# A change to a kernel

A Trainium2 kernel in raw Bass for eight cores. Each change is traced through the code before it is run; then its result is given, and at the end why.

## The inputs

From the reference program:

~~~python
D_MODEL = 1024
BATCH = 1
SEQ = 512
DEPTH = 2
N_MIXERS = 2
HEAD_DIM = 64
N_HEADS = D_MODEL // HEAD_DIM
DILATED_GROUPS = ((128, 1), (512, 4), (2048, 16))
N_GROUPS = len(DILATED_GROUPS)
ROPE_THETA = 500000.0
ROPE_DIM = HEAD_DIM // 4
BLK = 64
CONV_WIDTH = 3
FFN_HIDDEN = -(-8 * D_MODEL // (3 * 256)) * 256
NORM_EPS = 1e-6
NEG_INF = -1e30
kernel_name = "hybrid_dilated_attn_shortconv_adaln_encoder"
_drawn_inputs = setup_inputs
def setup_inputs(seed: int = 0) -> dict:
    key = jax.random.key(seed)
    ks = jax.random.split(key, 16)
    D, F = D_MODEL, FFN_HIDDEN
    n_a = (DEPTH + N_MIXERS - 1) // N_MIXERS
    n_b = DEPTH // N_MIXERS
    nrm = lambda k, shape, fan: jax.random.normal(k, shape, jnp.float32) * (fan ** -0.5)
    return {
        "x": jax.random.normal(ks[0], (BATCH, SEQ, D), jnp.float32),
        "c": jax.random.normal(ks[1], (BATCH, D), jnp.float32),
        "attn_w_qkv": nrm(ks[2], (n_a, D, N_GROUPS * 3 * D), D),
        "attn_w_o": nrm(ks[3], (n_a, D, D), D),
        "conv_w_in": nrm(ks[4], (n_b, D, 3 * D), D),
        "conv_w": nrm(ks[5], (n_b, CONV_WIDTH, D), CONV_WIDTH),
        "conv_w_out": nrm(ks[6], (n_b, D, D), D),
        "ada_w": nrm(ks[7], (DEPTH, D, 6 * D), D),
        "ada_b": 0.02 * jax.random.normal(ks[8], (DEPTH, 6 * D), jnp.float32),
        "norm_mix_g": 1.0 + 0.02 * jax.random.normal(ks[9], (DEPTH, D), jnp.float32),
        "norm_ffn_g": 1.0 + 0.02 * jax.random.normal(ks[10], (DEPTH, D), jnp.float32),
        "ffn_w_in": nrm(ks[11], (DEPTH, D, 2 * F), D),
        "ffn_w_out": nrm(ks[12], (DEPTH, F, D), F),
        "final_g": 1.0 + 0.02 * jax.random.normal(ks[13], (D,), jnp.float32),
    }
def setup_inputs(seed=0):
    import zlib
    import numpy as np
    out = dict(_drawn_inputs(seed))
    spreads = {}
    factors = {'norm_ffn_g': 2.885, 'norm_mix_g': 3.16, 'final_g': 2.779}
    for name, (base, spread) in spreads.items():
        noise = np.random.default_rng([zlib.crc32(name.encode()), seed]).standard_normal(out[name].shape)
        drawn = base * np.exp(spread * noise) if base else spread * noise
        out[name] = __import__('jax').numpy.asarray(drawn.astype(out[name].dtype))
    for name, factor in factors.items():
        out[name] = (out[name] * factor).astype(out[name].dtype)
    return out
~~~

## The kernel

This version passes the check below. Parts that the changes do not touch are left out, as marked.

~~~python
from contextlib import ExitStack
import numpy as np
import concourse.bass as bass
from concourse import mybir
F32 = mybir.dt.float32
F32R = mybir.dt.float32r
ALU = mybir.AluOpType
ACT = mybir.ActivationFunctionType
AXIS = mybir.AxisListType
P = 128
CORES = 8
D = 1024
S = 512
KT = D // P
F = 2816
FT = F // P
DH = 64
HEADS = D // DH
GROUPS = 3
EPS = 1e-6
SCALE = DH ** -0.5
NEG = -1e30
OWN = S // CORES
T = OWN + 2
REACH = 64
DILATION = (1, 4, 16)
GROUP_ORDER = (1, 2, 0)
CLASSES = 4
PER = S // CLASSES
ROWS = P // CLASSES
FROM, NQ = 16, 17
TQ = CLASSES * NQ
W0 = CLASSES * 49
CHUNK0 = W0 // 2
LEFT = CLASSES * FROM + 1
NEAR = W0 // CLASSES
AS = slice(FROM, FROM + NQ)
KLEN = {1: S, 2: S, 0: W0}
KCOL = {1: 0, 2: S, 0: 2 * S}
KEYS = 2 * S + W0
SCOL = {1: 0, 2: PER, 0: 2 * PER}
SCORES = 2 * PER + W0
QUARTERS = 4
QF = D // QUARTERS
SLAB = KT * QF
HALF = D // 2
QHEADS = HEADS // QUARTERS
RING, MORE = 7, 13
HI = 2
ARING = 5
HEAD_SLOTS = (2, 3, 4, 5)
JOBS = 12
FIRST_JOBS = 2
JOB_VEC = (1, 0, 2, 3, 4, 5, 7, 6, 8, 9, 10, 11)
QUERIES = (("Q", 1), ("Q", 2), ("Q", 0))
VALUE_SLABS = (("V", 1), ("V", 2))
QUARTER_SLABS = (("Q", 1), ("K", 0), ("Q", 2), ("Q", 0), ("V", 0), ("K", 1), ("K", 2))
QUARTER_SLABS_LAST = (("Q", 1), ("K", 1), ("Q", 2), ("K", 0), ("Q", 0), ("K", 2))
TILES = (("Q", 1, 0), ("K", 0, 0), ("Q", 2, 0), ("K", 0, 1), ("Q", 0, 0), ("V", 0, 0),
         *(("K", g, part) for g in (1, 2) for part in (0, 1)))
TILES_LAST = (("Q", 1, 0), ("K", 1, 0), ("Q", 2, 0), ("K", 0, 0), ("Q", 0, 0), ("K", 2, 0),
              *(("K", g, 1) for g in (1, 0, 2)), ("V", 0, 0))
NT = len(TILES)
def qkv_stream():
    order = []
    for q in range(QUARTERS):
        last = q == QUARTERS - 1
        order += [(what, g, q) for what, g in (QUARTER_SLABS_LAST if last else QUARTER_SLABS)]
        if q:
            order += [(what, g, q - 1) for what, g in VALUE_SLABS]
        if last:
            order += [(what, g, q) for what, g in (("V", 0), *VALUE_SLABS)]
    return order
STREAM = qkv_stream()
SLAB_OF = {slab: n for n, slab in enumerate(STREAM)}
QKV_SLABS = len(STREAM)
ALL_TILES = TILES * (QUARTERS - 1) + TILES_LAST
QKV_TILES = len(ALL_TILES)
WO = QKV_SLABS
PAIRS = FT // 2
FFN0 = WO + QUARTERS
CONV_IN = FFN0 + 3 * PAIRS
CONV_OUT = CONV_IN + 3 * QUARTERS
FFN1 = CONV_OUT + QUARTERS
SLABS = FFN1 + 3 * PAIRS
FFNS = (FFN0, FFN1)
def ffn_order():
    order = []
    for t in range(PAIRS):
        order += [("gate", t), ("up", t)] + ([("down", t - 1)] if t else [])
    return order + [("down", PAIRS - 1)]
FFN_ORDER = ffn_order()
FFN_AT = {slab: i for i, slab in enumerate(FFN_ORDER)}
SPLIT_SLABS = (("K", 1), ("K", 2))
SPLITS = [n for n in range(QKV_SLABS) if STREAM[n][:2] in SPLIT_SLABS]
SPLIT_NO = {n: i for i, n in enumerate(SPLITS)}
COLUMN_BANKS = 4
DOWN_BANK = 4
NORM_BANK = 6
SBANK, PTBANK, XBANK, OBANK, QBANK = 2, 4, 5, 7, 7
YBANKS = (4, 5, 6)
SH1, SC1, G1, SH2, SC2, G2 = (KT * n for n in range(6))
L1 = 6 * KT
GATES = (G1, G2, L1 + G1, L1 + G2)
SHIFTS = (SH2, L1 + SH1, L1 + SH2)
SCALES = (SC1, SC2, L1 + SC1, L1 + SC2)
ALL_T, OWN_T = slice(0, T), slice(1, OWN + 1)
COLS = (ALL_T, ALL_T, OWN_T, OWN_T)
GROUPS_OF = (QUARTERS, 2, QUARTERS, 2)
BEFORE = (0, 4, 6, 10)
SLOT_CHUNKS = ((0, 0, 0, 0, 0, 2, 1, 1, 1, 1), *((1, 0, 1, 1, 2, 3, 4, 3, 4, 3),) * 2, (1, 0, 1, 3, 2, 3, 3, 3, 4, 0),
               (0, 3, 3, 2, 2))
CHUNKS = [divmod(c, KT) for c in range(JOBS * KT)]
CHUNK_SLOT = [slot for slot, n in enumerate(sum(SLOT_CHUNKS, ())) for _ in range(n)]
CHUNK_LEAD = 4
HEAD_CHUNKS = FIRST_JOBS * KT
SLAB_0_AFTER = HEAD_CHUNKS - 4
assert len(CHUNK_SLOT) + HEAD_CHUNKS == len(CHUNKS)
def tile_slab(j):
    what, g, _ = ALL_TILES[j]
    return SLAB_OF[what, g, j // NT]
def last_tile(n):
    if n >= QKV_SLABS:
        return QKV_TILES + n - QKV_SLABS + 1
    return max(j for j in range(QKV_TILES) if tile_slab(j) == n) + 1
def chunk_buffers():
    slots, before, uses, last, count = [], [], [], {}, {}
    for c in range(JOBS * KT):
        slot = c % (ARING + 2 * len(HEAD_SLOTS)) if c < HEAD_CHUNKS else (c - HEAD_CHUNKS) % ARING
        slots.append(slot)
        before.append(last.get(slot))
        last[slot] = c
        count[slot] = count.get(slot, 0) + 1
        uses.append(count[slot])
    return slots, before, uses
ADA_SLOT, ADA_BEFORE, ADA_USE = chunk_buffers()
def head_chunks(slot):
    own = [ARING + 2 * HEAD_SLOTS.index(slot) + i for i in range(2)]
    return max(c for c in range(HEAD_CHUNKS) if ADA_SLOT[c] in own) + 1
def mix_steps():
    steps = []
    for q in range(QUARTERS - 1):
        steps += [(q, slice(0, 4), k, slice(2 * rp, 2 * rp + 2)) for k in range(KT) for rp in (0, 1)]
    for heads in (slice(0, 2), slice(2, 4)):
        steps += [(QUARTERS - 1, heads, k, slice(0, CLASSES)) for k in range(KT)]
    return steps
MIXES = mix_steps()
MIXES_TO = [max(i for i, step in enumerate(MIXES) if step[0] == q) + 1 for q in range(QUARTERS)]
# ... lines 149 to 160 left out
        for i, slot in enumerate(s):
            at["S"].setdefault(base + slot, []).append(2 * q + i)
        for i, slot in enumerate(t):
            at["T"].setdefault(base + slot, []).append(QHEADS * q + i)
        for slot, n in mixes:
# ... lines 166 to 169 left out
AT = attention_slots()
SLOTS = max(AT["O"]) + 1
def release_time(n):
    if n >= QKV_SLABS:
        return SLOTS + n - QKV_SLABS + 1
    what, g, q = STREAM[n]
    if (what, g) in VALUE_SLABS:
        return min(slot for slot, quarters in AT["O"].items() if q in quarters) + 0.7
    return last_tile(n)
LAST_KEYS = QKV_TILES - 1
MORE_TIMES = (LAST_KEYS,) * 6 + (SLOTS - 1,) * 2 + (SLOTS - 0.3,) * 2 + (SLOTS,) * 3
assert len(MORE_TIMES) == MORE
def raw_buffers():
    free = {k: k - RING for k in range(RING)}
    free |= {RING + i: time for i, time in enumerate(MORE_TIMES)}
    slots, before, uses, times, last = [], [], [], [], {}
    for n in range(SLABS):
        slot = min(free, key=lambda k: (free[k], k))
        slots.append(slot)
        before.append(last.get(slot))
        uses.append(sum(k == slot for k in slots))
        times.append(free[slot])
        last[slot] = n
        free[slot] = release_time(n)
    return slots, before, uses, times
def hi_buffers():
    slots, before, last = {}, {}, {}
    for i, n in enumerate(SPLITS):
        slot = slots[n] = i % HI
        before[n] = last.get(slot)
        last[slot] = n
    return slots, before
RAW_SLOT, RAW_BEFORE, RAW_USE, RAW_TIME = raw_buffers()
HI_SLOT, HI_BEFORE = hi_buffers()
def chunk_time(c):
    before = ADA_BEFORE[c]
    free = CHUNK_SLOT[before - HEAD_CHUNKS] + 1 if before >= HEAD_CHUNKS else 0
    slot = CHUNK_SLOT[c - HEAD_CHUNKS]
    return max(free, slot - CHUNK_LEAD) - (0.5 if slot >= QKV_TILES else 0)
def chunks_before(n):
    return sum(chunk_time(c) < RAW_TIME[n] for c in range(HEAD_CHUNKS, len(CHUNKS)))
SPLIT_AHEAD = ((4, 6),) * (QUARTERS - 1) + ((-1, 3),)
HIGHS_AT = {NT * q + slot: [SPLITS[2 * q + i]] for q in range(QUARTERS) for i, slot in enumerate(SPLIT_AHEAD[q])}
AT["W"] = {QKV_TILES + 1: [WO, WO + 1], QKV_TILES + 2: [WO + 2], QKV_TILES + 3: [WO + 3]}
TURN_QUERIES = TILES.index((*QUERIES[-1], 0)) + 1
def encoder(nc, xT, xown, cb, wstream, adaw, adab, gains, convw, masks, rope, ident, edges, yout):
    with ExitStack() as ctx:
        at = [(nc.sbuf_base + 63) // 64 * 64]
        def sb(name, shape, dt=F32):
            t = nc.alloc_sbuf_tensor_at(name, shape, dt, offset=at[0])
            at[0] += (4 * int(np.prod(shape[1:])) + 63) // 64 * 64
            return t
        def sem(name):
            return ctx.enter_context(nc.semaphore(name))
        ring_at = at[0]
        raw1 = sb("w_raw", [P, RING, SLAB])
        whi1_at = at[0]
        whi1 = sb("w_hi", [P, HI, SLAB], F32R)
        h_at = at[0]
        hh = sb("h_hi", [P, KT, S], F32R)
        hl = sb("h_lo", [P, KT, S], F32R)
        tok_at = at[0]
        htok = sb("h_by_token", [P, CLASSES, D])
        near_at = at[0]
        hwin = sb("h_near", [P, KT, W0])
        k_at = at[0]
        K = sb("keys", [P, 2, KEYS])
        PT = sb("probs_t", [P, CLASSES, 2, QHEADS, NQ])
# ... lines 238 to 267 left out
        warm = sb("table_load", [1, 8])
        nmax = sb("neg_max", [P, 2])
        turn = sb("turn", [P, 2])
        den = sb("denom", [P, 2])
        rden = sb("denom_inv", [P, 2])
        assert at[0] <= nc.sbuf_usable_end, (at[0], nc.sbuf_usable_end)
        at[0] = ring_at
        wlo1 = sb("w_lo", [P, RING, SLAB], F32R)
        raw2 = []
        for i, a in enumerate((h_at, h_at + 4 * SLAB, h_at + 8 * SLAB, h_at + 12 * SLAB, whi1_at, whi1_at + 4 * SLAB,
                               tok_at, tok_at + 4 * SLAB, y_at, y_at + 4 * SLAB,
                               ada_at, ada_at + 4 * SLAB, ada_at + 8 * SLAB)):
            at[0] = a
            raw2.append(sb(f"w_raw_more{i}", [P, SLAB]))
        assert y_at + 8 * SLAB <= rope_at and ada_at + 12 * SLAB <= y_at
        at[0] = y_at
        xall = sb("x_all", [P, KT, S])
        assert at[0] <= rope_at
        at[0] = tok_at
# ... lines 287 to 308 left out
        ps = ctx.enter_context(nc.psum_tensor("ps", [P, 8, 512], F32))
        flat = ps[:, :, :].rearrange("p b n -> p (b n)")
        raw_in = [sem(f"raw_in{i}") for i in range(RING + MORE)]
# ... lines 312 to 332 left out
        hi_ready = sem("hi_ready")
        lo_ready = sem("lo_ready")
        tile_done = sem("tile_done")
# ... lines 336 to 344 left out
        y_done = sem("y_done")
        y_ready = sem("y_ready")
        pv_done = sem("pv_done")
# ... lines 348 to 369 left out
        for j, (what, g, part) in enumerate(ALL_TILES):
            q = j // NT
            if what == "Q":
                bank_of[j] = QBANK
            else:
                bank_of[j] = len(uses) % 2
                bank_read[j] = uses[-2] if len(uses) >= 2 else None
            if what == "K" or (what, g) == QUERIES[-1]:
                rotation[j] = len(rotation) + 1
            if what == "K":
                uses.append((qk_read, rotation[j]))
            elif what == "V":
                uses.append((v_ready, q + 1))
        QK_QUARTER = 1 + 2 * GROUPS
        def keys_ready(pair):
            q, half_ = divmod(pair, 2)
            return max(rotation[j] for j in range(q * NT, q * NT + NT) if ALL_TILES[j][::2] == ("K", half_))
        def hi(n, cols):
            return whi1[:, HI_SLOT[n], cols]
        def lo(n, cols):
            return wlo1[:, RAW_SLOT[n], cols]
        def raw(n, cols):
            i = RAW_SLOT[n]
            return raw1[:, i, cols] if i < RING else raw2[i - RING][:, cols]
        def ada(c):
            i = ADA_SLOT[c]
            if i < ARING:
                return aring[:, i, :]
            slot, a = divmod(i - ARING, 2)
            return raw1[:, HEAD_SLOTS[slot], a * D:a * D + D]
        def by_class(t, m):
            return t.rearrange("p (r m) -> p r m", m=m)
        def split(n):
            return n in SPLIT_NO
        def half(i):
            return slice(DH * i, DH * i + DH)
        def group(i, g):
            n = KT // GROUPS_OF[i]
            return range(n * g, n * g + n)
        def column_bank(n, first):
            return (n - first) % COLUMN_BANKS
        def ffn_slab(layer, what, t):
            return FFNS[layer] + FFN_AT[what, t]
        def ffn_bank(what, t):
            return (2 * t + (what == "up")) % COLUMN_BANKS
        ALL = slice(0, SLAB)
        FREED = ((tile_done, LAST_KEYS),) * 6 + ((y_done, len(MIXES)),) * 2 + ((pv_done, QUARTERS),) * 2 + (
            (mod_ready, JOBS * KT),) * 3
        block = ctx.enter_context(nc.Block())
        @block.sync
        def _(sp):
            def load_slab(n):
                slot = RAW_SLOT[n]
                before = RAW_BEFORE[n]
                if before is not None and (before >= QKV_SLABS or STREAM[before][:2] not in VALUE_SLABS):
                    sp.wait_ge(tile_done, last_tile(before))
                elif before is not None:
                    sp.wait_ge(pv_done, STREAM[before][2] + 1)
                elif slot in HEAD_SLOTS:
                    sp.wait_ge(mod_ready, head_chunks(slot))
                elif slot >= RING:
                    sp.wait_ge(*FREED[slot - RING])
                sp.dma_start(raw(n, ALL), wstream[n]).then_inc(raw_in[slot], 16)
            def load_chunk(c):
                if ADA_BEFORE[c] is not None:
                    sp.wait_ge(mod_ready, ADA_BEFORE[c] + 1)
                sp.dma_start(ada(c), adaw[CHUNKS[c]]).then_inc(ada_in[ADA_SLOT[c]], 16)
            sp.dma_start(cond[:, :], cb).then_inc(small_in, 16)
            sp.dma_start(bias[:, :], adab).then_inc(small_in, 16)
            sp.dma_start(gain[:, :], gains).then_inc(small_in, 16)
            sp.dma_start(idn[:, :], ident).then_inc(ident_in, 16)
            for i in range(4):
                sp.dma_start(xall[:, 2 * i:2 * i + 2, :], xT[:, 2 * i:2 * i + 2, :]).then_inc(x_in[i], 16)
            for c in range(HEAD_CHUNKS):
                if c == SLAB_0_AFTER:
                    load_slab(0)
                load_chunk(c)
            load_slab(1)
            for dst, src in ((cosT, rope[0]), (sinT, rope[1]), (mask, masks), (cw, convw), (edge, edges)):
                sp.dma_start(dst[:, :], src).then_inc(tables_in, 16)
            c = HEAD_CHUNKS
            for n in range(2, SLABS):
                while c < HEAD_CHUNKS + chunks_before(n):
                    load_chunk(c)
                    c += 1
                load_slab(n)
                if n == WO + 1:
                    sp.wait_ge(qk_ready, QUARTERS * QK_QUARTER)
                    sp.dma_start(x[:, :, :], xown).then_inc(xown_in, 16)
            for i in range(2):
                sp.wait_ge(fin_ready, i + 1)
                sp.dma_start(yout[:, 4 * i:4 * i + 4, :], h[:, 4 * i:4 * i + 4, OWN_T]).then_inc(out_done, 16)
            sp.wait_ge(out_done, 32)
        @block.scalar
        def _(act):
            highs_done = [0]
            def highs(upto):
                for n in range(highs_done[0], upto + 1):
                    highs_done[0] = n + 1
                    if not split(n):
                        continue
                    if HI_BEFORE[n] is not None:
                        act.wait_ge(tile_done, last_tile(HI_BEFORE[n]))
                    act.wait_ge(raw_in[RAW_SLOT[n]], 16 * RAW_USE[n])
                    nc.scalar.copy(hi(n, ALL), raw(n, ALL)).then_inc(hi_ready, 1)
            act.wait_ge(small_in, 48)
            nc.scalar.activation(cond[:, :], cond[:, :], ACT.Silu).then_inc(cond_ready, 1)
            for k in range(KT):
                act.wait_ge(x_in[k // 2], 16)
                nc.scalar.activation(sqall[:, k, :], xall[:, k, :], ACT.Square).then_inc(sqall_ready, 1)
            act.wait_ge(setup, 1)
            act.wait_ge(ssqall_ready, 1)
            nc.scalar.activation(stdall[:, 0, :], ps[:, NORM_BANK, :], ACT.Sqrt, bias=eps[:, 0:1],
                                 scale=1.0 / D).then_inc(stdall_ready, 1)
            act.wait_ge(gain_ready, 1)
            for k in range(KT):
# ... lines 486 to 488 left out
                nc.scalar.activation(by_class(hwin[:, k, :], NEAR), by_class(xall[:, k, :], PER)[:, :, 0:NEAR], ACT.Identity,
                                     bias=shift, scale=scale).then_inc(hwin_ready, 1)
                nc.scalar.activation(hh[:, k, :], xall[:, k, :], ACT.Identity, bias=shift, scale=scale).then_inc(hhi_ready, 1)
            def take_turned(k):
                act.wait_ge(xt_done, k + 1)
                nc.scalar.copy(htok[:, :, k * P:k * P + P],
                               ps[:, XBANK + k % 2, :].rearrange("p (r n) -> p r n", r=CLASSES)).then_inc(xt_ready, 1)
            def take_probs(hd):
                act.wait_ge(s_read, hd + 1)
                b = hd % 2
                nc.scalar.activation(probs[:, b, :], probs[:, b, :], ACT.Exp, bias=nmax[:, b:b + 1], scale=-1.0,
                                     accum_out=den[:, b:b + 1]).then_inc(exp_done, 1)
            def take_pt(hd):
                q, h = divmod(hd, QHEADS)
                act.wait_ge(pt_done, hd + 1)
                if h == 0 and q:
                    act.wait_ge(y_done, MIXES_TO[q - 1])
                    act.wait_ge(pv_done, q)
                bank = PTBANK + h % 2
                far = ps[:, bank, 0:2 * P].rearrange("p (g r n) -> p r g n", g=2, r=CLASSES)
                near = ps[0:CHUNK0, bank, 2 * P:4 * P].rearrange("p (c r n) -> p c r n", c=2, r=CLASSES)
                nc.scalar.copy(PT[:, :, :, h, :], far[:, :, :, 0:NQ]).then_inc(pt_ready, 1)
                nc.scalar.copy(PT0[:, h, :, :].rearrange("p c (r a) -> p c r a", r=CLASSES),
                               near[:, :, :, 0:NQ]).then_inc(pt_ready, 1)
            def take_mixed(i):
                q, heads, k, classes = MIXES[i]
                act.wait_ge(y_done, i + 1)
                if q:
                    act.wait_ge(pv_done, q)
                r, n = classes.stop - classes.start, heads.stop - heads.start
                src = ps[:, YBANKS[i % 3], 0:2 * r * n * NQ]
                dst = mixed[:, k, classes, :, :]
                if n < QHEADS:
                    src = src.rearrange("p (r g m) -> p r g m", r=r, g=2)
                    dst = dst.rearrange("p r (g h) a -> p r g (h a)", g=2)[:, :, :, heads.start * NQ:heads.stop * NQ]
                else:
                    dst = dst.rearrange("p r m a -> p (r m a)")
                nc.scalar.copy(dst, src).then_inc(y_ready, 1)
            def take_o(q):
                act.wait_ge(pv_done, q + 1)
                nc.scalar.copy(o_all[:, 2 * q:2 * q + 2, :].rearrange("p i (a r) -> p i r a", r=CLASSES),
                               ps[:, OBANK, 0:2 * TQ].rearrange("p (i r a) -> p i r a", i=2, r=CLASSES)).then_inc(o_ready, 1)
            for j in range(SLOTS):
                for q in AT["O"].get(j, ()):
                    take_o(q)
                for hd in AT["T"].get(j, ()):
                    take_pt(hd)
                mixes = AT["Y"].get(j, ())
                for pair in AT["S"].get(j, ()):
                    take_probs(2 * pair)
                    for i in mixes[:1]:
                        take_mixed(i)
                    mixes = mixes[1:]
                    take_probs(2 * pair + 1)
                for i in mixes:
                    take_mixed(i)
                for k in AT["X"].get(j, ()):
                    take_turned(k)
                for n in HIGHS_AT.get(j, ()):
                    highs(n)
                if j < QKV_TILES and ALL_TILES[j][0] == "V":
                    q = j // NT
                    act.wait_ge(tile_done, j + 1)
                    if q >= 2:
                        act.wait_ge(pv_done, q - 1)
                    nc.scalar.copy(V0[:, q % 2, :, :],
                                   ps[0:CHUNK0, bank_of[j], :].rearrange("p (a n) -> p a n", a=2)).then_inc(v_ready, 1)
            warmed = [0]
            def load_table(function):
                nc.scalar.activation(warm[:, warmed[0]:warmed[0] + 1], eps[0:1, 0:1], function)
                warmed[0] += 1
            def square(i):
                for g in range(GROUPS_OF[i]):
                    act.wait_ge(x_upd, BEFORE[i] + g + 1)
                    ks = slice(group(i, g).start, group(i, g).stop)
                    nc.scalar.activation(squares[:, ks, COLS[i]], x[:, ks, COLS[i]], ACT.Square).then_inc(sq_ready, 1)
                act.wait_ge(ssq_ready, i + 1)
                nc.scalar.activation(std[:, COLS[i]], ps[:, NORM_BANK, COLS[i]], ACT.Sqrt, bias=eps[:, 0:1],
                                     scale=1.0 / D).then_inc(std_ready, 1)
            def gates(layer):
                for i in range(PAIRS):
                    c = layer * PAIRS + i
                    act.wait_ge(tile_done, last_tile(ffn_slab(layer, "gate", i)))
                    if c >= 2:
                        act.wait_ge(hid_ready, c - 1)
# ... lines 574 to 579 left out
                act.wait_ge(down_half, layer + 1)
                nc.scalar.copy(tok[rows, 0, :], ps[rows, DOWN_BANK, :]).then_inc(tok_act, 1)
            load_table(ACT.Sqrt)
            square(0)
# ... lines 584 to 587 left out
            for i in range(QUARTERS):
                n = CONV_IN + 3 * i
                act.wait_ge(tile_done, last_tile(n))
                if i >= 2:
                    act.wait_ge(cu_ready, i - 1)
                nc.scalar.copy(ctok[:, i % 2, :, :], ps[:, column_bank(n, CONV_IN), 0:2 * T].rearrange(
                    "p (a m) -> p a m", a=2)).then_inc(c_ready, 1)
                act.wait_ge(tile_done, last_tile(n + 2))
                if i >= 2:
                    act.wait_ge(b_turned, i - 1)
                nc.scalar.copy(btok[:, i % 2, :], ps[:, column_bank(n + 2, CONV_IN), 0:QF]).then_inc(b_copied, 1)
            for i in range(QUARTERS):
                n = CONV_OUT + i
                act.wait_ge(tile_done, last_tile(n))
                act.wait_ge(b_turned, QUARTERS + i - 1)
                nc.scalar.copy(btok[:, i % 2, :], ps[:, column_bank(n, CONV_OUT), 0:QF]).then_inc(b_copied, 1)
            square(2)
            load_table(ACT.Silu)
            gates(1)
            load_table(ACT.Sqrt)
            square(3)
        @block.vector
        def _(dve):
            links, lows_done = [0], [0]
            def link(ins):
                links[0] += 1
                ins.then_inc(link_dve, 1)
                dve.wait_ge(link_dve, links[0])
            def lows(upto):
                for n in range(lows_done[0], upto + 1):
                    lows_done[0] = n + 1
                    if not split(n):
                        continue
                    dve.wait_ge(hi_ready, SPLIT_NO[n] + 1)
                    nc.vector.tensor_tensor(lo(n, ALL), raw(n, ALL), hi(n, ALL).bitcast(F32),
                                            ALU.subtract).then_inc(lo_ready, 1)
            def chunk(c):
                job, k = CHUNKS[c]
                dve.wait_ge(ada_in[ADA_SLOT[c]], 16 * ADA_USE[c])
                m = KT * JOB_VEC[job] + k
                nc.vector.tensor_tensor_reduce(ada(c), ada(c), cond[:, :], 1.0, bias[:, m:m + 1], ALU.mult, ALU.add,
                                               modv[:, m:m + 1]).then_inc(mod_ready, 1)
            def mod_gain(i, vec):
                g = slice(KT * i, KT * i + KT)
                dve.wait_ge(mod_ready, KT * JOB_VEC.index(vec // KT) + KT)
                nc.vector.scalar_tensor_tensor(out=aff[:, g], in0=modv[:, vec:vec + KT], scalar=1.0, in1=gain[:, g],
                                               op0=ALU.add, op1=ALU.mult).then_inc(gain_ready, 1)
                dve.wait_ge(gain_ready, i + 1)
# ... lines 636 to 651 left out
            for k in range(KT):
# ... lines 653 to 657 left out
                nc.vector.tensor_tensor(hl[:, k, :], xall[:, k, :], hh[:, k, :].bitcast(F32),
                                        ALU.subtract).then_inc(hlo_dve, 1)
            swap = [(r + 8) % 16 if r < 16 else r for r in range(32)]
            def rotate(j):
                count = rotation[j]
                what, g, part = ALL_TILES[j]
                dve.wait_ge(tile_done, j + 1)
                n = KLEN[g] if what == "K" else 2 * GROUPS * TQ
                src, a, b = ps[:, bank_of[j], 0:n], ropeA[:, 0:n], ropeB[:, 0:n]
# ... lines 667 to 683 left out
            def masked(hd):
                b = hd % 2
                dve.wait_ge(s_done, hd // 2 + 1)
                if hd >= 2:
                    dve.wait_ge(pt_done, hd - 1)
                nc.vector.memset(turn[:, b:b + 1], 0.0)
                nc.vector.tensor_tensor_reduce(probs[:, b, :], ps[:, SBANK + b, 0:SCORES], mask[:, :], -SCALE, 3e38,
                                               ALU.add, ALU.min, nmax[:, b:b + 1]).then_inc(s_read, 1)
            def normalise(hd):
                b = hd % 2
                dve.wait_ge(exp_done, hd + 1)
                link(nc.vector.reciprocal(rden[:, b:b + 1], den[:, b:b + 1]))
                nc.vector.tensor_scalar(probs[:, b, :], probs[:, b, :], rden[:, b:b + 1], None,
                                        ALU.mult).then_inc(prob_ready, 1)
            dve.wait_ge(tables_in, 5 * 16)
            for j in range(SLOTS):
                chunks = [HEAD_CHUNKS + i for i, slot in enumerate(CHUNK_SLOT) if slot == j]
                for pair in AT["S"].get(j, ()):
                    masked(2 * pair)
                    masked(2 * pair + 1)
                    for c in chunks[:1]:
                        chunk(c)
                    chunks = chunks[1:]
                    normalise(2 * pair)
                    normalise(2 * pair + 1)
                for n in HIGHS_AT.get(j, ()):
                    lows(n)
                for c in chunks:
                    chunk(c)
                if j < QKV_TILES:
                    if j % NT == TURN_QUERIES:
                        rotate(j - 1)
                    if j in rotation and ALL_TILES[j][0] == "K":
                        rotate(j)
            def by_k(t, first, k, m):
                return t[:, first + k.start:first + k.stop].unsqueeze(2).broadcast_to([P, k.stop - k.start, m])
            def residual(i, g, bank, first=0):
                cols = COLS[i]
                m = cols.stop - cols.start
                for c, k in enumerate(group(i, g)):
                    last = nc.vector.scalar_tensor_tensor(out=x[:, k, cols], in0=ps[:, bank, first + c * m:first + c * m + m],
                                                          scalar=modv[:, GATES[i] + k:GATES[i] + k + 1],
                                                          in1=x[:, k, cols], op0=ALU.mult, op1=ALU.add)
                last.then_inc(x_upd, 1)
# ... lines 728 to 746 left out
            def gated(layer):
                cols = COLS[1 + 2 * layer]
                m = cols.stop - cols.start
                for i in range(PAIRS):
                    c = layer * PAIRS + i
                    dve.wait_ge(tile_done, last_tile(ffn_slab(layer, "up", i)))
                    dve.wait_ge(gate_ready, c + 1)
                    nc.vector.tensor_tensor(hid[:, 2 * i:2 * i + 2, cols], gate[:, c % 2, :, cols],
                                            ps[:, ffn_bank("up", i), 0:2 * m].rearrange("p (a m) -> p a m", a=2),
                                            ALU.mult).then_inc(hid_ready, 1)
            def down(layer):
                rows = slice(0, P if layer else T)
                dve.wait_ge(tile_done, last_tile(ffn_slab(layer, "down", PAIRS - 1)))
                nc.vector.tensor_copy(tok[rows, 1, :], ps[rows, DOWN_BANK + 1, :]).then_inc(tok_dve, 1)
                for g in range(2):
                    dve.wait_ge(turned, 2 * layer + g + 1)
                    residual(1 + 2 * layer, g, g)
# ... lines 764 to 769 left out
            for g in range(QUARTERS):
                dve.wait_ge(tile_done, last_tile(WO + g))
                residual(0, g, column_bank(WO + g, WO))
            norm(0)
# ... lines 774 to 776 left out
            for i in range(QUARTERS):
                n, b = CONV_IN + 3 * i, i % 2
                dve.wait_ge(tile_done, last_tile(n + 1))
                dve.wait_ge(c_ready, i + 1)
                nc.vector.tensor_tensor(cu[:, b, :, :], ctok[:, b, :, :], ps[:, column_bank(n + 1, CONV_IN), 0:2 * T].rearrange(
# ... lines 782 to 800 left out
                dve.wait_ge(b_turned, QUARTERS + g + 1)
                residual(2, g, column_bank(CONV_OUT + g, CONV_OUT), QF)
            norm(2)
            gated(1)
            down(1)
            norm(3)
        @block.tensor
        def _(pe):
            def weights(n):
                if split(n):
                    pe.wait_ge(lo_ready, SPLIT_NO[n] + 1)
                else:
                    pe.wait_ge(raw_in[RAW_SLOT[n]], 16 * RAW_USE[n])
            def turn_tokens(k):
                pe.wait_ge(hall_ready, k + 1)
                if k >= 2:
                    pe.wait_ge(xt_ready, k - 1)
                for r in range(CLASSES):
                    last = nc.tensor.transpose(ps[:, XBANK + k % 2, r * P:r * P + P], xall[:, k, r * P:r * P + P],
                                               idn[:, :])
                last.then_inc(xt_done, 1)
            def scores(pair):
                q, part = divmod(pair, 2)
                pe.wait_ge(qk_ready, keys_ready(pair))
                pe.wait_ge(zeroed, 1)
                if pair:
                    pe.wait_ge(s_read, 2 * pair)
                for i, g in enumerate(GROUP_ORDER):
                    n = PER if g else W0
                    for r in range(CLASSES):
# ... lines 831 to 836 left out
            def mixed_before(hd):
                at = min(slot for slot, heads in AT["T"].items() if hd in heads)
                return sum(len(steps) for slot, steps in AT["Y"].items() if slot < at)
            def transpose(hd):
                b = hd % 2
                pe.wait_ge(prob_ready, hd + 1)
                if hd >= 2:
                    pe.wait_ge(pt_ready, 2 * (hd - 1))
                if mixed_before(hd):
                    pe.wait_ge(y_ready, mixed_before(hd))
                for i in range(4):
                    n, col = (P, i * P) if i < 2 else (CHUNK0, 2 * P + (i - 2) * CHUNK0)
                    last = nc.tensor.transpose(ps[0:n, PTBANK + b, i * P:i * P + P], probs[:, b, col:col + n], idn[:, :])
                last.then_inc(pt_done, 1)
            def mix(i):
# ... lines 852 to 856 left out
                for r in range(classes.start, classes.stop):
# ... lines 858 to 865 left out
                    else:
                        last = nc.tensor.matmul(ps[:, YBANKS[i % 3], to], htok[:, r, k * P:k * P + P], probs_of,
                                                start=True, stop=True)
                last.then_inc(y_done, 1)
            def values(q):
                pe.wait_ge(y_ready, MIXES_TO[q])
                pe.wait_ge(v_ready, q + 1)
                for pair in (0, 1):
# ... lines 874 to 883 left out
                    for c in (0, 1):
                        for b in (0, 1):
                            h = 2 * pair + b
                            last = nc.tensor.matmul(ps[half(b), OBANK, pair * TQ:pair * TQ + TQ],
                                                    V0[:, q % 2, c, h * DH:h * DH + DH], PT0[:, h, c, :],
                                                    start=False, stop=(c == 1))
                last.then_inc(pv_done, 1)
            def three(out_, a_hi, a_lo, b_hi, b_lo, first, stop):
                nc.tensor.matmul(out_, a_hi, b_hi, start=first, stop=False)
                nc.tensor.matmul(out_, a_lo, b_hi, start=False, stop=False)
                return nc.tensor.matmul(out_, a_hi, b_lo, start=False, stop=stop)
            def tile(j):
                what, g, part = ALL_TILES[j]
                q, n, bank = j // NT, tile_slab(j), bank_of[j]
                if (what, g) == QUERIES[0] and q:
                    pe.wait_ge(qk_read, rotation[(q - 1) * NT + TURN_QUERIES - 1])
                    if q >= 2:
                        pe.wait_ge(o_ready, q - 1)
                if what != "Q" and bank_read[j] is not None:
                    pe.wait_ge(*bank_read[j])
                weights(n)
                if what == "Q":
                    for pair in (0, 1):
                        i = 2 * GROUP_ORDER.index(g) + pair
                        for k in range(KT):
                            if j == 0:
                                pe.wait_ge(hwin_ready, k + 1)
                            for b in (0, 1):
                                w = slice(k * QF + pair * P + b * DH, k * QF + pair * P + b * DH + DH)
                                last = nc.tensor.matmul(ps[half(b), bank, i * TQ:i * TQ + TQ], raw(n, w),
                                                        by_class(hwin[:, k, :], NEAR)[:, :, AS], start=(k == 0), stop=(k == KT - 1))
                elif what == "V":
                    for a in (0, 1):
                        for k in range(KT):
                            w = slice(k * QF, k * QF + QF)
                            t = slice(a * CHUNK0, a * CHUNK0 + CHUNK0)
                            last = nc.tensor.matmul(ps[0:CHUNK0, bank, a * QF:a * QF + QF], hwin[:, k, t], raw(n, w),
                                                    start=(k == 0), stop=(k == KT - 1))
                else:
                    for k in range(KT):
                        w = slice(k * QF + part * P, k * QF + part * P + P)
                        if g:
                            if j < NT:
                                pe.wait_ge(hlo_dve, k + 1)
                            last = three(ps[:, bank, :], hi(n, w), lo(n, w), hh[:, k, :], hl[:, k, :],
                                         k == 0, k == KT - 1)
                        else:
                            last = nc.tensor.matmul(ps[:, bank, 0:W0], raw(n, w), hwin[:, k, :], start=(k == 0),
                                                    stop=(k == KT - 1))
                last.then_inc(tile_done, 1)
            def clear(bank, n):
                for b in (0, 1):
                    nc.tensor.matmul(ps[half(b), bank, 0:n], zeros[:, :], cosT[:, 0:n], start=True, stop=False)
            def output(n, ks):
                bank = column_bank(n, WO)
                weights(n)
                if ks.start == 0:
                    clear(bank, 2 * T)
                for blk in (0, 1):
                    for k in ks:
                        for b in (0, 1):
                            w = slice(k * QF + blk * P + b * DH, k * QF + blk * P + b * DH + DH)
                            last = nc.tensor.matmul(ps[half(b), bank, blk * T:blk * T + T], raw(n, w), o_all[:, k, ALL_T],
                                                    start=False, stop=(blk == 1 and k == KT - 1))
                return last
# ... lines 949 to 956 left out
            for j in range(SLOTS):
# ... lines 958 to 963 left out
                for n in AT["W"].get(j, ()):
                    if n - WO < 2:
                        pe.wait_ge(*uses[n - WO - 2])
                    pe.wait_ge(o_ready, QUARTERS - 1)
                    output(n, range(KT - 2))
# ... lines 969 to 972 left out
                if j < QKV_TILES:
                    tile(j)
            def column(n, src, cols, bank, ready=None, per=1, read=None):
                weights(n)
                if read is not None:
                    pe.wait_ge(*read)
                m = cols.stop - cols.start
                for blk in (0, 1):
                    for k in range(KT):
                        if blk == 0 and ready is not None and k % per == 0:
                            pe.wait_ge(ready[0], ready[1] + k // per + 1)
                        for b in (0, 1):
                            w = slice(k * QF + blk * P + b * DH, k * QF + blk * P + b * DH + DH)
                            last = nc.tensor.matmul(ps[half(b), bank, blk * m:blk * m + m], raw(n, w), src[:, k, cols],
                                                    start=(k == 0), stop=(k == KT - 1))
                last.then_inc(tile_done, 1)
            def square_sums(i, g):
                pe.wait_ge(sq_ready, BEFORE[i] + g + 1)
                for k in group(i, g):
                    for b in (0, 1):
                        last = nc.tensor.matmul(ps[half(b), NORM_BANK, COLS[i]], ones[:, :], squares[:, k, COLS[i]],
                                                start=(k == 0), stop=(k == KT - 1))
                if g == GROUPS_OF[i] - 1:
                    last.then_inc(ssq_ready, 1)
            def turn(rows, src, to):
                if rows.stop == P:
                    return nc.tensor.matmul(to, src, fold[:, :], start=True, stop=True)
                return nc.tensor.transpose(to, src, idn[rows, rows])
            def down(layer, t):
# ... lines 1002 to 1005 left out
                for g in range(2):
# ... lines 1007 to 1012 left out
                    if t == PAIRS - 1 and g == 0:
                        last.then_inc(down_half, 1)
                last.then_inc(tile_done, 1)
            def ffn(layer):
                cols = COLS[1 + 2 * layer]
# ... lines 1018 to 1035 left out
            for i in range(QUARTERS):
                pe.wait_ge(o_ready, QUARTERS)
                output(WO + i, range(KT - 2, KT)).then_inc(tile_done, 1)
            for g in range(QUARTERS):
                square_sums(0, g)
            ffn(0)
            def conv_read(j):
                if j < COLUMN_BANKS:
                    return None
                before, its = divmod(j - COLUMN_BANKS, 3)
                return (c_ready, cu_ready, y_made)[its], before + 1
            def by_token(n, src, bank, read, ready=False):
                weights(n)
                pe.wait_ge(*read) if read else None
                for k in range(KT):
                    if ready and k % 2 == 0:
                        pe.wait_ge(y_made, k // 2 + 1)
                    last = nc.tensor.matmul(ps[half(k % 2), bank, 0:QF], src[:, k, :], raw(n, slice(k * QF, k * QF + QF)),
                                            start=k < 2, stop=k >= KT - 2)
                last.then_inc(tile_done, 1)
            def turn_b(i, bank):
                pe.wait_ge(b_copied, i + 1)
                for a in (0, 1):
                    c = QF + a * OWN
                    last = turn(slice(0, P), btok[:, i % 2, a * P:a * P + P], ps[:, bank, c:c + OWN])
                last.then_inc(b_turned, 1)
# ... lines 1062 to 1081 left out
def core_tokens(core):
    return (OWN * core - LEFT + np.arange(S)) % S
# ... lines 1084 to 1103 left out
        for part, sign in ((0, -1), (half, 1)):
# ... lines 1105 to 1110 left out
def column_slabs(w):
    n = w.shape[1] // QF
    return w.reshape(KT, P, n, QF).transpose(2, 1, 0, 3).reshape(n, P, SLAB)
# ... lines 1114 to 1116 left out
    for what, g, q in STREAM:
        out.append(column_slabs(qkv[:, g, "QKV".index(what), q * QF:q * QF + QF]))
    out.append(column_slabs(wo))
    def ffn(w_in, w_out):
        slabs = {"gate": column_slabs(w_in[:, :F]), "up": column_slabs(w_in[:, F:]),
                 "down": w_out.reshape(PAIRS, 2, P, D).transpose(0, 2, 1, 3).reshape(PAIRS, P, SLAB)}
        out.append(np.stack([slabs[what][t] for what, t in FFN_ORDER]))
# ... lines 1124 to 1131 left out
def feature_major(v):
    return np.ascontiguousarray(v.reshape(-1, P).T)
def kernel(x, c, attn_w_qkv, attn_w_o, conv_w_in, conv_w, conv_w_out, ada_w, ada_b, norm_mix_g, norm_ffn_g,
# ... lines 1135 to 1162 left out
    args = [nc.dram_tensor(k, v.shape, mybir.dt.from_np(v.dtype), kind="ExternalInput").ap()
            for k, v in maps[0].items()]
    args.append(nc.dram_tensor("y", (P, KT, OWN), F32, kind="ExternalOutput").ap())
# ... lines 1166 to 1169 left out
~~~

## The check

Each version is built for the chip and then run in the instruction-level simulator with its race detector on. The run must end, and the outputs must be finite and agree with the reference within bounds. A version can fail by a data race, a semaphore race, a deadlock, NaN or inf, wrong values, a read of memory that it has not written, or a refusal by the build. The simulator fills memory that was never written with NaN and refuses most reads of bytes that still belong to an earlier tile. The race detector takes semaphore waits and drains, with what follows from them, as order. Queue order serves between TensorE's matmuls and transposes, except in the row-tile case below; on another engine it does not order a compute instruction's write after an earlier compute instruction's read, whatever the distance. It also counts as data races, when nothing orders them, two engines on one PSUM bank and 32-partition quadrant, reads included; two matmuls from different row tiles of one tiling mode into one bank and quadrant; and two Pool instructions in which different Q7 cores both read or both write the same 16 partitions, the cores being counted from each operand's start partition. A wait on an engine's compute instruction covers its earlier compute instructions. Most reads of SBUF or PSUM bytes last written under another tensor's name are refused, padding included.

## Change 1, to the kernel above

~~~diff
--- before.py
+++ after.py
@@ -45,7 +45,7 @@
 SLAB = KT * QF
 HALF = D // 2
 QHEADS = HEADS // QUARTERS
-RING, MORE = 7, 13
+RING, MORE = 8, 12
 HI = 2
 ARING = 5
 HEAD_SLOTS = (2, 3, 4, 5)
@@ -92,8 +92,8 @@
 FFN_ORDER = ffn_order()
 FFN_AT = {slab: i for i, slab in enumerate(FFN_ORDER)}
 SPLIT_SLABS = (("K", 1), ("K", 2))
-SPLITS = [n for n in range(QKV_SLABS) if STREAM[n][:2] in SPLIT_SLABS]
-SPLIT_NO = {n: i for i, n in enumerate(SPLITS)}
+SPLITS = [j for j, (what, g, _) in enumerate(ALL_TILES) if (what, g) in SPLIT_SLABS]
+SPLIT_NO = {j: i for i, j in enumerate(SPLITS)}
 COLUMN_BANKS = 4
 DOWN_BANK = 4
 NORM_BANK = 6
@@ -177,7 +177,7 @@
         return min(slot for slot, quarters in AT["O"].items() if q in quarters) + 0.7
     return last_tile(n)
 LAST_KEYS = QKV_TILES - 1
-MORE_TIMES = (LAST_KEYS,) * 6 + (SLOTS - 1,) * 2 + (SLOTS - 0.3,) * 2 + (SLOTS,) * 3
+MORE_TIMES = (LAST_KEYS,) * 5 + (SLOTS - 1,) * 2 + (SLOTS - 0.3,) * 2 + (SLOTS,) * 3
 assert len(MORE_TIMES) == MORE
 def raw_buffers():
     free = {k: k - RING for k in range(RING)}
@@ -192,15 +192,7 @@
         last[slot] = n
         free[slot] = release_time(n)
     return slots, before, uses, times
-def hi_buffers():
-    slots, before, last = {}, {}, {}
-    for i, n in enumerate(SPLITS):
-        slot = slots[n] = i % HI
-        before[n] = last.get(slot)
-        last[slot] = n
-    return slots, before
 RAW_SLOT, RAW_BEFORE, RAW_USE, RAW_TIME = raw_buffers()
-HI_SLOT, HI_BEFORE = hi_buffers()
 def chunk_time(c):
     before = ADA_BEFORE[c]
     free = CHUNK_SLOT[before - HEAD_CHUNKS] + 1 if before >= HEAD_CHUNKS else 0
@@ -208,8 +200,8 @@
     return max(free, slot - CHUNK_LEAD) - (0.5 if slot >= QKV_TILES else 0)
 def chunks_before(n):
     return sum(chunk_time(c) < RAW_TIME[n] for c in range(HEAD_CHUNKS, len(CHUNKS)))
-SPLIT_AHEAD = ((4, 6),) * (QUARTERS - 1) + ((-1, 3),)
-HIGHS_AT = {NT * q + slot: [SPLITS[2 * q + i]] for q in range(QUARTERS) for i, slot in enumerate(SPLIT_AHEAD[q])}
+SPLIT_AHEAD = ((4, 5, 7, 8),) * (QUARTERS - 1) + ((-1, 3, 4, 6),)
+HIGHS_AT = {NT * q + slot: SPLITS[4 * q + i] for q in range(QUARTERS) for i, slot in enumerate(SPLIT_AHEAD[q])}
 AT["W"] = {QKV_TILES + 1: [WO, WO + 1], QKV_TILES + 2: [WO + 2], QKV_TILES + 3: [WO + 3]}
 TURN_QUERIES = TILES.index((*QUERIES[-1], 0)) + 1
 def encoder(nc, xT, xown, cb, wstream, adaw, adab, gains, convw, masks, rope, ident, edges, yout):
@@ -224,7 +216,7 @@
         ring_at = at[0]
         raw1 = sb("w_raw", [P, RING, SLAB])
         whi1_at = at[0]
-        whi1 = sb("w_hi", [P, HI, SLAB], F32R)
+        whi1 = sb("w_hi", [P, HI, SLAB // 2], F32R)
         h_at = at[0]
         hh = sb("h_hi", [P, KT, S], F32R)
         hl = sb("h_lo", [P, KT, S], F32R)
@@ -274,7 +266,7 @@
         at[0] = ring_at
         wlo1 = sb("w_lo", [P, RING, SLAB], F32R)
         raw2 = []
-        for i, a in enumerate((h_at, h_at + 4 * SLAB, h_at + 8 * SLAB, h_at + 12 * SLAB, whi1_at, whi1_at + 4 * SLAB,
+        for i, a in enumerate((h_at, h_at + 4 * SLAB, h_at + 8 * SLAB, h_at + 12 * SLAB, whi1_at,
                                tok_at, tok_at + 4 * SLAB, y_at, y_at + 4 * SLAB,
                                ada_at, ada_at + 4 * SLAB, ada_at + 8 * SLAB)):
             at[0] = a
@@ -384,10 +376,14 @@
         def keys_ready(pair):
             q, half_ = divmod(pair, 2)
             return max(rotation[j] for j in range(q * NT, q * NT + NT) if ALL_TILES[j][::2] == ("K", half_))
-        def hi(n, cols):
-            return whi1[:, HI_SLOT[n], cols]
-        def lo(n, cols):
-            return wlo1[:, RAW_SLOT[n], cols]
+        def part_of(t, part):
+            return t.rearrange("p (k f) -> p k f", k=KT)[:, :, part * P:part * P + P]
+        def hi(j):
+            return whi1[:, SPLIT_NO[j] % HI, :].rearrange("p (k f) -> p k f", k=KT)
+        def lo(j):
+            return part_of(wlo1[:, RAW_SLOT[tile_slab(j)], :], ALL_TILES[j][2])
+        def unsplit(j):
+            return part_of(raw1[:, RAW_SLOT[tile_slab(j)], :], ALL_TILES[j][2])
         def raw(n, cols):
             i = RAW_SLOT[n]
             return raw1[:, i, cols] if i < RING else raw2[i - RING][:, cols]
@@ -399,8 +395,6 @@
             return raw1[:, HEAD_SLOTS[slot], a * D:a * D + D]
         def by_class(t, m):
             return t.rearrange("p (r m) -> p r m", m=m)
-        def split(n):
-            return n in SPLIT_NO
         def half(i):
             return slice(DH * i, DH * i + DH)
         def group(i, g):
@@ -413,7 +407,7 @@
         def ffn_bank(what, t):
             return (2 * t + (what == "up")) % COLUMN_BANKS
         ALL = slice(0, SLAB)
-        FREED = ((tile_done, LAST_KEYS),) * 6 + ((y_done, len(MIXES)),) * 2 + ((pv_done, QUARTERS),) * 2 + (
+        FREED = ((tile_done, LAST_KEYS),) * 5 + ((y_done, len(MIXES)),) * 2 + ((pv_done, QUARTERS),) * 2 + (
             (mod_ready, JOBS * KT),) * 3
         block = ctx.enter_context(nc.Block())
         @block.sync
@@ -462,16 +456,12 @@
             sp.wait_ge(out_done, 32)
         @block.scalar
         def _(act):
-            highs_done = [0]
-            def highs(upto):
-                for n in range(highs_done[0], upto + 1):
-                    highs_done[0] = n + 1
-                    if not split(n):
-                        continue
-                    if HI_BEFORE[n] is not None:
-                        act.wait_ge(tile_done, last_tile(HI_BEFORE[n]))
-                    act.wait_ge(raw_in[RAW_SLOT[n]], 16 * RAW_USE[n])
-                    nc.scalar.copy(hi(n, ALL), raw(n, ALL)).then_inc(hi_ready, 1)
+            def high(j):
+                i, n = SPLIT_NO[j], tile_slab(j)
+                if i >= HI:
+                    act.wait_ge(tile_done, SPLITS[i - HI] + 1)
+                act.wait_ge(raw_in[RAW_SLOT[n]], 16 * RAW_USE[n])
+                nc.scalar.copy(hi(j), unsplit(j)).then_inc(hi_ready, 1)
             act.wait_ge(small_in, 48)
             nc.scalar.activation(cond[:, :], cond[:, :], ACT.Silu).then_inc(cond_ready, 1)
             for k in range(KT):
@@ -544,8 +534,8 @@
                     take_mixed(i)
                 for k in AT["X"].get(j, ()):
                     take_turned(k)
-                for n in HIGHS_AT.get(j, ()):
-                    highs(n)
+                if j in HIGHS_AT:
+                    high(HIGHS_AT[j])
                 if j < QKV_TILES and ALL_TILES[j][0] == "V":
                     q = j // NT
                     act.wait_ge(tile_done, j + 1)
@@ -608,19 +598,14 @@
             square(3)
         @block.vector
         def _(dve):
-            links, lows_done = [0], [0]
+            links = [0]
             def link(ins):
                 links[0] += 1
                 ins.then_inc(link_dve, 1)
                 dve.wait_ge(link_dve, links[0])
-            def lows(upto):
-                for n in range(lows_done[0], upto + 1):
-                    lows_done[0] = n + 1
-                    if not split(n):
-                        continue
-                    dve.wait_ge(hi_ready, SPLIT_NO[n] + 1)
-                    nc.vector.tensor_tensor(lo(n, ALL), raw(n, ALL), hi(n, ALL).bitcast(F32),
-                                            ALU.subtract).then_inc(lo_ready, 1)
+            def low(j):
+                dve.wait_ge(hi_ready, SPLIT_NO[j] + 1)
+                nc.vector.tensor_tensor(lo(j), unsplit(j), hi(j).bitcast(F32), ALU.subtract).then_inc(lo_ready, 1)
             def chunk(c):
                 job, k = CHUNKS[c]
                 dve.wait_ge(ada_in[ADA_SLOT[c]], 16 * ADA_USE[c])
@@ -706,8 +691,8 @@
                     chunks = chunks[1:]
                     normalise(2 * pair)
                     normalise(2 * pair + 1)
-                for n in HIGHS_AT.get(j, ()):
-                    lows(n)
+                if j in HIGHS_AT:
+                    low(HIGHS_AT[j])
                 for c in chunks:
                     chunk(c)
                 if j < QKV_TILES:
@@ -807,10 +792,7 @@
         @block.tensor
         def _(pe):
             def weights(n):
-                if split(n):
-                    pe.wait_ge(lo_ready, SPLIT_NO[n] + 1)
-                else:
-                    pe.wait_ge(raw_in[RAW_SLOT[n]], 16 * RAW_USE[n])
+                pe.wait_ge(raw_in[RAW_SLOT[n]], 16 * RAW_USE[n])
             def turn_tokens(k):
                 pe.wait_ge(hall_ready, k + 1)
                 if k >= 2:
@@ -901,7 +883,10 @@
                         pe.wait_ge(o_ready, q - 1)
                 if what != "Q" and bank_read[j] is not None:
                     pe.wait_ge(*bank_read[j])
-                weights(n)
+                if j in SPLIT_NO:
+                    pe.wait_ge(lo_ready, SPLIT_NO[j] + 1)
+                else:
+                    weights(n)
                 if what == "Q":
                     for pair in (0, 1):
                         i = 2 * GROUP_ORDER.index(g) + pair
@@ -925,7 +910,7 @@
                         if g:
                             if j < NT:
                                 pe.wait_ge(hlo_dve, k + 1)
-                            last = three(ps[:, bank, :], hi(n, w), lo(n, w), hh[:, k, :], hl[:, k, :],
+                            last = three(ps[:, bank, :], hi(j)[:, k, :], lo(j)[:, k, :], hh[:, k, :], hl[:, k, :],
                                          k == 0, k == KT - 1)
                         else:
                             last = nc.tensor.matmul(ps[:, bank, 0:W0], raw(n, w), hwin[:, k, :], start=(k == 0),
~~~

### Trace

**Step 1. The hunks in order.**
- `RING, MORE = 8, 12`: raw ring 7→8 slabs, extra slots 13→12, total still 20.
- `SPLITS`/`SPLIT_NO`: keyed by tile, not by slab.
- `MORE_TIMES`, `FREED`: the first group goes 6→5.
- `hi_buffers`, `HI_SLOT`, `HI_BEFORE` removed.
- `SPLIT_AHEAD`, `HIGHS_AT`: four splits per quarter, one per slot.
- `whi1`: half slabs. The `raw2` address list loses `whi1_at + 4 * SLAB`.
- `part_of`, `hi(j)`, `lo(j)`, `unsplit(j)` are new; `split(n)` is gone.
- `high(j)` on ACT and `low(j)` on DVE replace `highs`/`lows`. PE waits `lo_ready` per tile; `three` takes the new views.
- Indirectly: `RAW_SLOT`, `RAW_BEFORE`, `RAW_USE`, `RAW_TIME` and therefore `chunks_before(n)`, the sync queue's order.

**Step 2. Space and aliases.** SLAB = 2048, so a slab is 8192 bytes. The ring grows 57344→65536 and `whi1` shrinks 16384→8192, so `h_at` does not move. `raw2[4]` covers exactly the 8192 bytes of `whi1`. The list has 4+1+2+2+3 = 12 addresses, and `FREED` and `MORE_TIMES` have 5+2+2+3 = 12. The `whi1` slot waits `tile_done >= 39`, which is after tile 38, the last split tile.

**Step 3. Views.** `hi(j)`, `unsplit(j)` and `lo(j)` are all [128, 8, 128], and each `[:, k, :]` is 128 contiguous columns. Does the part 1 read meet bytes that `wlo1` wrote? Part 0 covers columns 256k..256k+127, part 1 covers 256k+128..256k+255. They are disjoint, and each `lo` byte is written by `low(j)` before tile j reads it. Operands are SBUF on ACT and DVE, as those engines may use.

**Step 4. Split buffers.** SPLITS = 6,7,8,9, 16..19, 26..29, 31,35,36,38. HIGHS_AT: 4→6, 5→7, 7→8, 8→9, the same at +10 and +20, then 29→31, 33→35, 34→36, 36→38; no key repeats. First trips: tiles 6 and 7 have i = 0, 1 and no reuse wait. Tile 8 at slot 7 waits `tile_done >= 7`. Middle: tile 16 (i=4) waits 9. Last: tile 38 (i=15) at slot 36 waits SPLITS[13]+1 = 36, i.e. tile 35. Each such tile is issued in an earlier PE slot. The DVE read of `hi` precedes the overwrite through `lo_ready` and `tile_done`.

**Step 5. Which raw slots, and when?** STREAM has 7+9+9+11 = 36 slabs, so WO = 36. Release times (`last_tile`):
- n0..7: 1,4,3,5,6,8,10,11
- n8..13: 14,13,15,16,18,20
- n16..22: 21,24,23,25,26,28,30
- n25..30: 31,37,33,38,35,39; n33: 40.

Value slabs 14,15 release at a+0.7, 23,24 at b+0.7, 31,32 at c+0.7. `attention_slots` is partly left out, so a, b, c are not printed. However, tile 20 waits `o_ready >= 1` and tile 30 waits `o_ready >= 2`, so a and b lie at about slots 20 and 30 or earlier.

The greedy choice takes releases in ascending order. Slabs 0..7 fill the ring, and slab n ≥ 8 takes the (n-7)th release. Taking a+0.7 = 20.7 and b+0.7 = 30.7: n21 at 20, n22/n23 at 20.7, n24 at 21, n25 at 23, n26 at 24, n27 at 25, n28 at 26, n29 at 28, n30 at 30, n31/n32 at 30.7, n33 at 31, n34 at 33, n35 at 35, n36 at 37, n37 at 38. All split slabs fall in slots below 8, so `raw1` and `wlo1` indexing is in range. Each split slab's load also has an earlier time than its `high` slot (24 < 29, 30 < 33).

**Step 6. What does the earlier time do to the sync queue?** The loop loads chunks while `c < HEAD_CHUNKS + chunks_before(n)`, then slab n. After n == WO+1 = 37 it stops at `sp.wait_ge(qk_ready, QUARTERS * QK_QUARTER)`, that is 28. Each quarter has 7 rotations (six K tiles and one for all the queries). The 28th is `rotation[38]`, produced by `rotate(38)` in DVE slot 38. The body of `rotate` is partly left out, but `keys_ready` equates `qk_ready` values with these counts.

DVE slot 38 runs all its chunks before `rotate(j)`. Are they loaded by then? CHUNK_SLOT sums: 6 + 22 + 22 = 50 for slots 0..29, then 1,0,1,3,2,3,3,3 = 16 for slots 30..37. So slot 38 holds entries 66..69, chunks 82,83,84,85. Slot 37 holds entries 63..65, chunks 79,80,81.

`chunk_time`: chunk 84 reuses ring slot 68 % 5 = 3, last used by chunk 79, in DVE slot 37, so free = 38. Time = max(38, 34) = 38. Chunk 85 follows 80: also 38. Chunks 82 and 83 follow 77 and 78 in slot 36: time 37.

`chunks_before(37)` counts `chunk_time(c) < RAW_TIME[37]`. With RAW_TIME 38, 38 < 38 is false, so chunks 84 and 85 come after slab 37 in the queue, behind the `qk_ready` wait.

**Step 7. Does this depend on a, b, c?** RAW_TIME[37] is the 30th release. Without value slabs, 26 releases are at or below 38; with a and b there are 30. So it is at most 38, and a small c would only lower it. With RING = 7 the same slab took the 31st release, a time above 38, which put chunks 84 and 85 first. That agrees with the earlier version running, and with c lying late.

**Step 8. The cycle.** SP waits for `qk_ready` 28. That needs `rotate(38)` on DVE. DVE is held in slot 38 at `dve.wait_ge(ada_in[ADA_SLOT[c]], 16 * ADA_USE[c])` for c = 84. That increment comes only from `load_chunk(84)`, which SP issues in the n = 38 iteration, after the wait. DVE's queue cannot pass the wait, and no other engine loads chunks.

**Step 9. Remaining places.** PE's `weights(n)` without the split branch serves only unsplit slabs among the printed callers. The reload of a split slab's ring slot waits `tile_done` of the slab's last tile, which covers the ACT and DVE reads through `hi_ready` and `lo_ready`. No race was found there.

**Step 10. Weighing.** The split by tile holds up. The ninth-bit detail is the schedule table: one more ring slot moves slab 37 to time 38, and a strict comparison leaves two modulation chunks behind a wait that depends on them. This happens on every schedule, since it is fixed queue order. The forecast is a deadlock among SP and DVE, with the other engines stopping behind them. The remaining doubt is the unseen slot table.

Verdict before the run: it deadlocks (chance of passing: 6 in 100).

### Result

The version deadlocked.

~~~text
DeadlockException: Deadlock detected!
simulate(): machine quiescent with 13 timeline(s) still parked — deadlock:
  Core 0: DVE waits for SP, SP waits for DVE.
  Core 0: DVE is stuck at I-1705 (CustomDveAnt, kernel.py:613): ada_in4 (Sem124) is 224 and must be >= 240. SP I-364 (DMACopy, kernel.py:430) would add 16, but comes 1 instruction after I-362, where SP is stuck; 2 more instructions would add to it.
  Core 0: SP is stuck at I-362 (DMACopy, kernel.py:452): qk_ready (Sem160) is 27 and must be >= 28. DVE I-1713 (TensorTensor, kernel.py:667) would add 1, but comes 5 instructions after I-1705, where DVE is stuck.
[cut]
~~~

## Trying a fix

Steps 6 and 8 found this cycle. The message narrows it to chunk 85: slot 4, fifteenth use, 240. Chunk 86's time, 37.5, adds to `chunks_before(37)`, so 84 was loaded. `qk_ready` 28 must be awaited after slab 38, which now takes the 31st release, as slab 37 did before.

~~~diff
--- before.py
+++ after.py
@@ -448,5 +448,5 @@
                     c += 1
                 load_slab(n)
-                if n == WO + 1:
+                if n == WO + 2:
                     sp.wait_ge(qk_ready, QUARTERS * QK_QUARTER)
                     sp.dma_start(x[:, :, :], xown).then_inc(xown_in, 16)
~~~

Slab 38 takes a release later than 38, as slab 37 did with seven slots, so chunk 85 is queued before the `qk_ready` wait and DVE can reach `rotate(38)`. Slab 38's own wait needs nothing from `xown`, and the buffers and the tile splits are untouched. The risk is a fault the deadlock hid, in a left-out reader or in the output phases after it; the passing version's order there is nearly the same. Chance of passing: 85 in 100.

The patched version passed the check.

The run confirms that the cycle is gone; the patched version was not run on a chip. The patch cures the fault and keeps the whole change. It gives up loading `xown` before slab 38. "must be awaited after slab 38" is too strong: the `qk_ready` wait has to follow chunk 85, so a place just before `load_slab(38)` would serve too. The 31st release's time rests partly on left-out slots.

## Why change 1 failed

A wait in a queue must not stand ahead of a load that the awaited count depends on. Both queues run in order here, and neither wait can be met. Before the change, slab 37 took a later release, which put every chunk of DVE slot 38 ahead of the wait.

A chip would hang as well (not run); the Trainium skill's page "Debugging Trainium Hangs" lists unsatisfiable semaphore waits as a cause.

The trace in hindsight. The forecast was right. Steps 6 to 8 decided it: slab 37 at time 38, the `qk_ready` wait, and `rotate(38)` behind the chunks of slot 38.

Step 6 is false in "chunks 84 and 85 come after slab 37": the sum also counts chunk 86, so chunk 84 is loaded first. Step 8's "for c = 84" should read 85. Step 10's "leaves two modulation chunks" should be one.

Steps 5 and 7 rested on unprinted slots for the value slabs. The message fits time 38 for slab 37, and the patched version's pass is consistent with a later time for slab 38.

To carry over. When a buffer count feeds a computed load order, recompute which loads fall before each fixed wait on that queue, and evaluate the comparison exactly as written. Include later entries with a smaller time: here the sum only says how many chunks to load in order, and the chunks that it counts need not be the chunks that are loaded.
